# A change to a kernel

A Trainium2 kernel in raw Bass. Each change is traced through the code before it is run; then its result is given, and at the end why.

## The inputs

From the reference program:

~~~python
D_MODEL = 1024
BATCH = 1
SEQ = 512
DEPTH = 1
HEAD_DIM = 128
HEADS_PER_GROUP = 4
DILATION_GROUPS = ((128, 1), (512, 4), (2048, 16))
N_GROUPS = 3
ATT_WIDTH = HEADS_PER_GROUP * HEAD_DIM
QKV_WIDTH = N_GROUPS * ATT_WIDTH
BAND_BLOCK = 128
LRU_WIDTH = D_MODEL
LRU_BLOCKS = 16
LRU_BLOCK_DIM = LRU_WIDTH // LRU_BLOCKS
CONV_WIDTH = 4
LRU_C = 8.0
N_BRANCHES = 2
NORM_EPS = 1e-6
NEG_INF = -1e30
SPLIT_SIZES = (QKV_WIDTH, QKV_WIDTH, QKV_WIDTH, ATT_WIDTH, LRU_WIDTH, LRU_WIDTH, N_BRANCHES * D_MODEL)
IN_WIDTH = 3 * QKV_WIDTH + ATT_WIDTH + 2 * LRU_WIDTH + N_BRANCHES * D_MODEL
DEPTH_2 = 2
HEAD_DIM_2 = 64
GM_GROUPS = 4
GM_CHUNK = 128
GM_WIDTH = GM_GROUPS * HEAD_DIM_2
DA_HEADS = 4
DA_QK_DIM = HEAD_DIM_2 // 2
DA_V_DIM = HEAD_DIM_2
DA_QK_WIDTH = DA_HEADS * 2 * DA_QK_DIM
DA_WIDTH = DA_HEADS * DA_V_DIM
NSA_HEADS = 8
NSA_KV_GROUPS = 2
NSA_WIDTH = NSA_HEADS * HEAD_DIM_2
NSA_KV_WIDTH = NSA_KV_GROUPS * HEAD_DIM_2
CMP_LEN = 32
CMP_STRIDE = 16
SLC_LEN = 64
def setup_inputs(seed=0):
    out = dict(first_inputs(seed))
    for name, value in second_inputs(seed + 1).items():
        if name != "x":
            out[name + "_2"] = value
    return out
def setup_inputs(seed=0):
    import zlib
    import numpy as np
    out = dict(_drawn_inputs(seed))
    spreads = {}
    factors = {'b_mod': 4.075,
     'g_pre': 3.17,
     'conv_b': 6.705,
     'b_rg': 64.0,
     'b_ig': 52.069,
     'g_post': 3.913,
     'gm_ln_g_2': 8.0,
     'gm_b_s_2': 2.962,
     'da_lambda_2': 8.0,
     'da_sub_g_2': 6.299,
     'nsa_cmp_pe_2': 48.731}
    for name, (base, spread) in spreads.items():
        noise = np.random.default_rng([zlib.crc32(name.encode()), seed]).standard_normal(out[name].shape)
        drawn = base * np.exp(spread * noise) if base else spread * noise
        out[name] = __import__('jax').numpy.asarray(drawn.astype(out[name].dtype))
    for name, factor in factors.items():
        out[name] = (out[name] * factor).astype(out[name].dtype)
    return out
~~~

## The kernel

This version passes the check below. Parts that the changes do not touch are left out, as marked.

~~~python
import math
import numpy as np
import concourse.bass as bass
from concourse import mybir
F32 = mybir.dt.float32
F32R = mybir.dt.float32r
ALU = mybir.AluOpType
ACT = mybir.ActivationFunctionType
AX = mybir.AxisListType.X
NEG = -1.0e30
BIG = 3.0e38
EPS = 1e-6
# ... lines 13 to 69 left out
    def up(self, key, by=1):
        self.n += by
        self.new[key] = self.n
        return self.sem, by
# ... lines 74 to 77 left out
class Eng(Sig):
# ... lines 79 to 81 left out
    def up(self, key, lets=None):
        if lets is not None:
            self.let[lets] = (self.name, key)
        return super().up(key)
    def wait_ge(self, sig, key):
        v = sig.value(key)
        if v > self.seen.get(sig.name, 0):
            self.e.wait_ge(sig.sem, v)
            self.seen[sig.name] = v
class Banks:
    def __init__(self, tiles, old):
        self.t, self.turn, self.held, self.at, self.let = tiles, {}, [None] * 8, {}, old.get("let", {})
# ... lines 94 to 97 left out
        before, self.held[i], self.at[key] = self.held[i], key, i
# ... lines 99 to 107 left out
    def add(name, w, c0, n, k0=0, nk=NK, kind="split"):
# ... lines 109 to 206 left out
NSA_ITEMS = [(c, b, br) for c in range(4) for b in (3, 0, 2, 1) for br in range(2)]
ALL = (0, 1, 2, 3, 4, 5, 6, 7)
B_DENSE, B_AUX = (0, 1, 2, 3), (4, 5, 6, 7)
# ... lines 210 to 216 left out
def build(nc, A, out, old):
    new = {}
    pe, act, dve, pool, sp = (Eng(nc, e, n, old, new) for e, n in (
# ... lines 220 to 222 left out
    def sig(name):
        return Sig(nc, name, old, new)
    sb_at = [(nc.sbuf_base + 63) // 64 * 64]
    def sb(name, cols, dt=F32, at=None):
        off = sb_at[0] if at is None else at
        t = nc.alloc_sbuf_tensor_at(name, [128, cols], dt, offset=off)
        if at is None:
            sb_at[0] += cols * 4
        assert off + cols * 4 <= nc.sbuf_usable_end, (name, off)
        return t
    ps = Banks([nc.alloc_psum_tensor(f"bank{i}", [128, 512], F32) for i in range(8)], old)
    x = sb("x", NK * S)[:, :].rearrange("p (c s) -> p c s", c=NK)
    at_h = sb_at[0]
    h_hi, h_lo = (sb(n, NK * S, F32R)[:, :].rearrange("p (c s) -> p c s", c=NK) for n in ("h_hi", "h_lo"))
    at_a = sb_at[0]
# ... lines 238 to 241 left out
    cst, o = {}, 0
    for n in RES:
        cst[n] = res[:, o:o + RESW.get(n, 128)]
# ... lines 245 to 251 stand in the diff
    csil = small[:, 0:16]
    mod = [small[:, 16:40], small[:, 40:112], small[:, 112:184]]
    amul = small[:, 184:240]
    mu, hg, gp = amul[:, 16:24], amul[:, 24:32], amul[:, 8:16]
# ... lines 256 to 263 stand in the diff
    xs = [sb(f"xs{i}", 1024, at=at_h + 8192 + 4096 * i) for i in range(4)]
    vs = [sb("vs0", 128, at=at_h + 24576)] + [tmp[4][:, 128 * i:128 * i + 128] for i in (3, 0, 1, 2)]
    sqs = [sb(f"sqs{i}", 1024, at=at_h + 4096 * i) for i in range(2)]
    xn = [sb(f"xn{c}", 512, at=at_h + 16384 + 2048 * c) for c in range(NK)]
    msum = [sb(f"msum{q}", 512, at=phase0 + 32768 + 2048 * q) for q in range(2)] * 2
    cb = [sb(f"cb{k}", 128, at=phase0 + 32768 + 4096 + 512 * k) for k in range(NK)]
    mw = [sb(f"mw{q}", 4096, at=(at_a + 16384 * q) if q < 2 else (phase0 + 16384 * (q - 2)))[:, :].rearrange(
        "p (k n) -> p k n", k=NK) for q in range(4)]
    outin = sb("outin", NK * S, at=phase0)[:, :].rearrange("p (c s) -> p c s", c=NK)
    phase1 = phase0 + NK * S * 4
    here = carve(phase1)
    upad = [here(f"upad{i}", 516) for i in range(2)]
    uc, lsg = ([here(f"{n}{i}", 512) for i in range(4)] for n in ("uc", "sg"))
    la, ii = ([here(f"{n}{i}", 512) for i in range(2)] for n in ("la", "ii"))
    la += [sb(f"la{i}", 512, at=at_a + 2048 * (4 + i)) for i in (2, 3)]
    ii += [sb(f"ii{i}", 512, at=at_a + 16384 + 2048 * (4 + i)) for i in (2, 3)]
    wrg, wig = here("wrg", 1024), here("wig", 1024)
    here = carve(phase1)
    gm, q_a, k_a = here("gm", 1280), here("q_a", 1536), here("k_a", 1536)
    vf = sb("vf", 512, at=phase1 + 2048)
    qk2 = [[q_a, k_a], [sb("q_b", 1536, at=at_a + 8192), sb("k_b", 1536, at=at_a + 24576)]]
    vg = here("vv", 3 * 4 * 256)[:, :].rearrange("p (g t n) -> p g t n", g=3, t=4)
    Es = [here(f"E1_{i}", 512) for i in range(8)]
    ast, amx, atx = [here(f"ast{i}", 64) for i in range(2)], here("amx", 64), here("atx", 64)
    mg = [sb(f"mg{i}", 512, at=phase1 + 5120 + 2048 * i) for i in range(6)]
    rs2 = mg[0]
    here = carve(phase0)
    l2t = here("l2t", 1024 + 64)
    NC_, NS_, CC, CS = l2t[:, 0:512], l2t[:, 512:1024], l2t[:, 1024:1056], l2t[:, 1056:1088]
    pcT = sb("pcT", 1024, at=phase0)
    gmb, wsT = here("gmb", 256), here("wsT", 512)
# ... lines 295 to 305 stand in the diff
    lamt = here("lamt", 200)
# ... lines 307 to 312 stand in the diff
    xa = sb("xa", 1024, at=at_a)
    gmu = sb("gmu", 1024, at=at_a + 16384)
    gx = sb("gx", 1024, at=at_a + 16384)
    dat = sb("dat", 1024, at=at_a + 4096)
    dq = sb("dq", 1024, at=at_a + 16384 + 4096)
    dk = sb("dk", 1024, at=at_a + 8192)
    DE = E5 + [sb(f"E2_{7 + i}", 512, at=at_a + 16384 + 8192 + 2048 * i) for i in range(2)] + exs[1:]
    swaps = [sb(f"swap{i}", 512, at=at_a + 16384 * i + 12288) for i in range(2)]
    groups = vector_rows(A)
    vcol, col, vspan = {}, 0, []
    for g in groups:
# ... lines 324 to 327 left out
        vspan.append((first, col))
    assert col <= 480
    def V(name, a=0, n=None):
        c0, m = vcol[name]
        return vec[:, c0 + a:c0 + (m if n is None else a + n)]
    units = weight_units()
    names = list(units)
    index = {n: i for i, n in enumerate(names)}
    split = [i for i, n in enumerate(names) if units[n][3] != "raw"]
    extra = {index[n] for n in names if n[0] == "dq" or n[0] == "g" and n[2] == 0 and n[1] != ("f", 0, 0)}
    place_of, prior, holder = {index["wo", 2]: 3, index["wo", 3]: 4}, {}, [None] * 5
    w_his += [sb("w_hi3", 2048, F32R, at=phase1 + 17408), sb("w_hi4", 2048, F32R, at=at_a + 8192)]
# ... lines 340 to 368 left out
    def sp_raw(limit):
        while upto["sp"] <= min(limit, len(names) - 1):
            i = upto["sp"]
            parts, nk, n, kind = units[names[i]]
            if i >= 2:
                if i - 2 in place_of:
                    sp.wait_ge(w_lo, (i - 2, halves(i - 2) - 1))
                else:
                    sp.wait_ge(pe, unit_end[names[i - 2], 0])
            for part, o0, w, *at_k in parts:
                k0, k1 = (at_k[0], at_k[0] + part[4]) if at_k else (0, nk)
                nc.sync.dma_start(view(raw[i % 2], nk, n)[:, k0:k1, o0:o0 + w], wview(*part)).then_inc(
# ... lines 381 to 390 left out
    def act_w(name, ahead=1, last=1):
        for i, h in due("act", name, ahead, last):
# ... lines 393 to 397 left out
            if i in extra and names[i][0] == "g" and names[i][1][2]:
                act.wait_ge(pe, ("ns", names[i][1][1], 31, 1))
# ... lines 400 to 404 left out
            nc.scalar.activation(o, r, ACT.Copy).then_inc(*w_hi.up((i, h)))
    def dve_w(name, ahead=1, last=1):
        for i, h in due("dve", name, ahead, last):
            dve.wait_ge(w_hi, (i, h))
            o, r = half(w_los[place_of[i]], i, h)
            nc.vector.tensor_tensor(o, r, half(w_his[place_of[i]], i, h)[0].bitcast(F32), ALU.subtract).then_inc(
# ... lines 411 to 494 left out
    def acc_key(st, i):
        j, k0, nk = pieces[st][i]
        return "acc", st, j, k0 + nk - 1
    def sp_ada(st, i):
        j, k0, nk = pieces[st][i]
# ... lines 500 to 502 left out
        if same:
            sp.wait_ge(dve, acc_key(st, same[-1]))
        elif st == ("f", 1, 0):
            sp.wait_ge(dve, acc_key(("f", 0, 1), i - 4))
        nc.sync.dma_start(view(t, nk, 512), wview(w, c0, 512, k0, nk)).then_inc(*landed.up((st, i), 16))
    def dve_ada(st, i):
        j, k0, nk = pieces[st][i]
# ... lines 510 to 553 left out
    COLS = (H0, H1, FULL)
# ... lines 555 to 561 left out
    def dve_nacc(st, c, hv):
        dve.wait_ge(act, ("sq", st, c, hv))
        dve.wait_ge(dve, PREV)
        nc.vector.tensor_tensor(nacc[:, COLS[hv]], nacc[:, COLS[hv]], tmp[(c - 1) % 3][:, COLS[hv]], ALU.add).then_inc(
# ... lines 566 to 577 left out
    def act_rstd(st, hv, key, lets, rstd=rstd):
        cols = COLS[hv]
        act.wait_ge(pe, key)
        ln_exp()
        nc.scalar.activation(rstd[:, cols], ps.of(lets)[:, cols], ACT.Ln, scale=1.0 / D, bias=eps_c).then_inc(
            *act.up(("ln", st, hv), lets=lets))
        act.wait_ge(act, PREV)
        nc.scalar.activation(rstd[:, cols], rstd[:, cols], ACT.Exp, scale=-0.5).then_inc(*act.up(("rstd", st, hv)))
    def act_modulate(st, hv, add, h_free, between=None):
        cols = COLS[hv]
        for c in range(NK):
# ... lines 589 to 592 left out
            nc.scalar.activation(h_hi[:, c, cols], y, ACT.Identity, bias=add[:, c:c + 1]).then_inc(*act.up(("hh", st, hv, c)))
            for f in (between or {}).get(c, ()):
                f()
    def dve_modulate(st, hv, mul, add, between=None, rstd=rstd):
        cols = COLS[hv]
        def low(c):
            dve.wait_ge(act, ("hh", st, hv, c))
            nc.vector.scalar_tensor_tensor(h_lo[:, c, cols], tmp[c % 4][:, cols], add[:, c:c + 1],
                                           h_hi[:, c, cols].bitcast(F32), ALU.add, ALU.subtract).then_inc(
                                               *dve.up(("h", st, hv, c)))
        for c in range(NK):
            if c == 0:
                dve.wait_ge(act, ("rstd", st, hv))
# ... lines 606 to 616 left out
    def act_split(key, c, src, by):
        act.wait_ge(dve, by)
        nc.scalar.activation(a_hi[:, c, :], src, ACT.Copy).then_inc(*act.up(("ah",) + key))
    def dve_split(key, c, src):
        dve.wait_ge(act, ("ah",) + key)
        nc.vector.tensor_tensor(a_lo[:, c, :], src, a_hi[:, c, :].bitcast(F32), ALU.subtract).then_inc(*dve.up(("a",) + key))
# ... lines 623 to 676 left out
    def sp_start():
# ... lines 678 to 689 left out
        sp.wait_ge(pool, "wg0")
# ... lines 691 to 697 left out
    def pe_vectors(g):
# ... lines 699 to 701 left out
        turn(t[:, 0:n], vs[g][0:n, 0:128]).then_inc(*pe.up(("vec", g)))
    def dve_vectors(g):
        a, b = vspan[g]
        dve.wait_ge(pe, ("vec", g))
        nc.vector.tensor_copy(vec[:, a:b], ps.of(("vec", g))[:, 0:b - a]).then_inc(*dve.up(("vec", g), lets=("vec", g)))
# ... lines 707 to 717 left out
    def pe_rstd():
        t = bank(("nrm", "b1"), (7,))
        pe.wait_ge(dve, "diag")
        nc.tensor.matmul(t[:, :], ones, nacc[:, :], start=True, stop=True).then_inc(*pe.up(("nrm", "b1")))
# ... lines 722 to 731 left out
    def pe_norm(st, hv):
        t = bank(("nrm", st, hv), F_AUX)
        pe.wait_ge(dve, ("nx", hv, NK - 1))
        nc.tensor.matmul(t[:, COLS[hv]], ones, nacc[:, COLS[hv]], start=True, stop=True).then_inc(*pe.up(("nrm", st, hv)))
# ... lines 736 to 852 left out
        at = 424 + 4 * (q % 2)
# ... lines 854 to 903 left out
        elif func in (ACT.Silu, ACT.Sigmoid, ACT.Tanh, ACT.Sqrt, ACT.Gelu_apprx_tanh):
            tables[0] = None
        return func
    def pe_gates_of(c):
        br, bi = bank(("br", c), B_AUX), bank(("bi", c), B_AUX)
# ... lines 909 to 1028 left out
        for ks in ((4, 5), (6, 7)):
# ... lines 1030 to 1382 left out
    def value_rows(e, key):
# ... lines 1384 to 1387 left out
        if e is act:
            nc.scalar.activation(o, src, ACT.Copy).then_inc(*act.up(key, lets=t))
# ... lines 1390 to 1420 left out
    def act_attention():
        att = None
        for s, name, j, done in att_sequence():
# ... lines 1424 to 1426 left out
            for m in range(4 if name[0] == "pa" else 2):
# ... lines 1428 to 1432 left out
                if name[0] == "qk" and m == 0:
# ... lines 1434 to 1439 left out
                    nc.scalar.activation(att_q(qk2[jh % 2][0][:, g * 512:g * 512 + 512], g), att_from(ps.of(key)[:, :], g),
                                         ACT.Copy).then_inc(*act.up(("q", jh, g), lets=key))
# ... lines 1442 to 1444 left out
                elif name[0] == "v" and m == 1:
                    act.wait_ge(pe, key)
                    nc.scalar.activation(vg[:, name[2], 2:4, :], ps.of(key)[:, :].rearrange("p (t n) -> p t n", t=2),
                                         ACT.Copy).then_inc(*act.up(name + (1,), lets=key))
# ... lines 1449 to 1468 left out
    def dve_attention():
        att = None
        for s, name, j, done in att_sequence():
# ... lines 1472 to 1474 left out
            for m in range(4 if name[0] == "pa" else 2):
# ... lines 1476 to 1484 left out
                if name[0] == "qk" and m == 1:
# ... lines 1486 to 1489 left out
                    kd, src = qk2[jh % 2][1][:, g * 512:g * 512 + 512], ps.of(key)[:, :]
                    if g:
                        kd, src = att_q(kd, g), att_from(src, g)
                    nc.vector.tensor_copy(kd, src).then_inc(*dve.up(("k", jh, g), lets=key))
# ... lines 1494 to 1519 left out
    def sp_attention():
        sp.wait_ge(dve, acc_key("b", 6))
# ... lines 1522 to 1525 left out
    def pe_out():
        us = {}
        for hv in range(2):
            for q in range(4):
                if hv == 0:
                    us[q] = unit(("wo", q))
                if (hv, q) == (0, 0):
                    dense(("wo", q), [(("wo", c, hv), bank(("wo", c, hv), W_DENSE)) for c in range(2)], us[q], 0, H, NK,
                          lambda k: pe.wait_ge(dve, ("h", "wo", 0, k)), cols=COLS[hv])
# ... lines 1535 to 1542 left out
    def act_wo(c, hv):
        cols = COLS[hv]
# ... lines 1545 to 1548 left out
        nc.scalar.activation(outin[:, c, cols], ps.of(("wo", c, hv))[:, cols], ACT.Copy, scale=gp[:, c:c + 1]).then_inc(
# ... lines 1550 to 1552 left out
        nc.scalar.activation(o[:, cols], ps.of(("wo", c, hv))[:, cols], ACT.Square).then_inc(
            *act.up(("sq", "b2", c, hv), lets=("wo", c, hv)))
    def act_out():
        for c in range(NK):
# ... lines 1557 to 1559 left out
            nc.scalar.activation(h_hi[:, c, :], outin[:, c, :], ACT.Copy).then_inc(*act.up(("hh", "wo", 0, c)))
# ... lines 1561 to 1579 left out
    def dve_wo_split(c):
        dve.wait_ge(act, ("hh", "wo", 0, c))
        nc.vector.tensor_tensor(h_lo[:, c, :], outin[:, c, :], h_hi[:, c, :].bitcast(F32), ALU.subtract).then_inc(
            *dve.up(("h", "wo", 0, c)))
    def dve_x(hv, between):
        cols = COLS[hv]
        def add(c):
            dve.wait_ge(dve, ("on", hv, c))
            nc.vector.tensor_tensor(x[:, c, cols], x[:, c, cols], outin[:, c, cols], ALU.add).then_inc(
                *dve.up(("xo", hv, c)))
        dve.wait_ge(act, ("rstd", "b2", hv))
        for c in range(NK):
            dve.wait_ge(act, ("z", c, hv))
            nc.vector.tensor_tensor(outin[:, c, cols], outin[:, c, cols], rstd[:, cols], ALU.mult).then_inc(
# ... lines 1594 to 1620 left out
    def pe_first(st, units_, ring):
        us = [(name, unit(name), [(key, bank(key, ring)) for key in keys]) for name, keys in units_]
        for hv in range(2):
            for name, u, fills in us:
# ... lines 1625 to 1633 left out
                dense(name, fills if hv else [(None, t) for _, t in fills], u, 0, H, NK,
                      lambda k: pe.wait_ge(dve, ("h", st, hv, k)), cols=COLS[hv], hook=hook)
# ... lines 1636 to 1712 left out
        add = md[:, 48 * i:48 * i + 8]
# ... lines 1714 to 1753 left out
    def dve_ffn(st):
# ... lines 1755 to 1757 left out
        add = md[:, k * 8:k * 8 + 8]
# ... lines 1759 to 1762 left out
        for n, name in ffn_units(st):
# ... lines 1764 to 1779 left out
            elif name[0] == "d":
# ... lines 1781 to 1783 left out
                elif (g, q) != (2, 3):
# ... lines 1785 to 1792 left out
    def sp_ffn(st):
        b4 = before(st)
        for n, name in ffn_units(st):
            sp_raw(index[name] + 2)
            for j in ([0, 1] if n == 0 else [n + 1]):
                if j < len(pieces[st]):
                    if j == 0:
                        if b4 is None:
                            sp.wait_ge(pe, ("wo", 7, 1))
                        elif b4[0] == "m":
                            sp.wait_ge(pe, ended(("o2", b4[1], 1)))
                    sp_ada(st, j)
    ld_da, ld_l2, ld_lam, ld_w2 = sig("da_in"), sig("l2_in"), sig("lam_in"), sig("w2_in")
# ... lines 1806 to 1811 stand in the diff
        return tmp[p % 2 * 2], tmp[p % 2 * 2 + 1]
    def rope_where(l, p):
        if p < 4:
            t = dat[:, 0:512], dat[:, 512:1024]
        else:
            t = NC_, NS_
        every = slice(0, 128)
        if p < 2:
# ... lines 1820 to 1830 stand in the diff
            act.wait_ge(dve, ("rd", l, p - 2))
        nc.scalar.activation(pair(p)[0][:, :], ps.of(key)[:, :], ACT.Copy).then_inc(*act.up(("rq", l, p), lets=key))
    def sp_rope(l, p):
        n = 16 if p < 4 else 32
        sp.wait_ge(act, ("rq", l, p))
        for r in range(0, 128, n):
            o = r ^ n
            nc.sync.dma_start(swaps[p % 2][r:r + n, :], pair(p)[0][o:o + n, :]).then_inc(*swap_in[p % 2].up((l, p), 16))
    def dve_rope(l, p):
        (cos, sin), dsts = rope_where(l, p)
        q0, q1 = pair(p)
        dve.wait_ge(ld_da if p < 4 else ld_l2, l)
        dve.wait_ge(act, ("rq", l, p))
        nc.vector.tensor_tensor(q1[:, :], q0[:, :], cos, ALU.mult).then_inc(*dve.up(("rc", l, p)))
        q0 = swaps[p % 2]
# ... lines 1846 to 1854 stand in the diff
    def pe_da(l):
        od = [None]
        def step(s):
            if s < 16:
                c, b, par = DA_ITEMS[s]
                w = (b + 1) * 128
                for m in range(2):
                    t = bank(("ds", l, s, m), M_SC)
                    pe.wait_ge(dve, ("rd", l, 3))
                    r = slice((par * 2 + m) * 32, (par * 2 + m) * 32 + 32)
# ... lines 1865 to 1867 left out
            if 0 <= n < 16 and n % 2 == 0:
# ... lines 1869 to 1880 left out
                m.then_inc(*pe.up(("dav", l, n + 1)))
# ... lines 1882 to 1889 left out
            if s in (12, 20):
# ... lines 1891 to 1893 left out
                nc.tensor.matmul(t[:, :], cst["bones"], nacc[:, :], start=True, stop=True).then_inc(*pe.up(("db", l, c)))
# ... lines 1895 to 1900 left out
    def act_da_copy(l, n):
# ... lines 1902 to 1905 left out
        if n >= 4:
            act.wait_ge(pe, ("dav", l, (n - 4) // 2 * 2 + 1))
        nc.scalar.activation(da_P[n % 4][:, 0:w], ps.of(("dt", l, n))[:, 0:w], ACT.Copy).then_inc(
            *act.up(("dp", l, n), lets=("dt", l, n)))
    def dve_da(l):
# ... lines 1911 to 1926 left out
        for s in range(22):
# ... lines 1928 to 1946 left out
            if s in (17, 21):
# ... lines 1948 to 1950 left out
                nc.vector.scalar_tensor_tensor(nacc[:, :], o, lv[:, 7:8], rstd[:, :], ALU.mult, ALU.mult).then_inc(
# ... lines 1952 to 1954 left out
    def act_da(l):
        def first_map(n):
# ... lines 1957 to 1960 left out
            nc.scalar.activation(E0, E0, ACT.Copy, scale=sts[n][:, 2:3]).then_inc(*act.up(("dk", l, n)))
        for s in range(22):
# ... lines 1963 to 1977 left out
            if s in (11, 19):
                c = s // 19
                o = dat[:, c * 512:c * 512 + 512]
                act.wait_ge(pe, ("dav", l, 8 * c + 7))
                nc.scalar.activation(o, ps.of(("od", l, c))[:, :], ACT.Copy).then_inc(*act.up(("do", l, c), lets=("od", l, c)))
# ... lines 1983 to 1985 left out
                nc.scalar.activation(nacc[:, :], o, ACT.Square).then_inc(*act.up(("dsq", l, c)))
            if s in (12, 20):
                c = s // 20
                act.wait_ge(pe, ("db", l, c))
                nc.scalar.activation(rstd[:, :], ps.of(("db", l, c))[:, :], use(ACT.Ln), scale=1.0 / 64, bias=eps_c).then_inc(
                    *act.up(("dln", l, c), lets=("db", l, c)))
                act.wait_ge(act, PREV)
                nc.scalar.activation(rstd[:, :], rstd[:, :], use(ACT.Exp), scale=-0.5).then_inc(*act.up(("drs", l, c)))
# ... lines 1994 to 2030 left out
    def act_hidden(l, m):
        t = ps.of(("hb", l, m))
        act.wait_ge(pe, ("hb", l, m))
        nc.scalar.activation(hsum[0:64, :], t[64:128, 0:256], ACT.Copy).then_inc(*act.up(("h1", l, m)))
# ... lines 2035 to 2056 left out
    def act_hidden_turn(l, m):
        act.wait_ge(pe, ("ht", l, m))
        nc.scalar.activation(hid[m][:, :], ps.of(("ht", l, m))[:, 0:128], ACT.Copy).then_inc(
# ... lines 2060 to 2069 left out
    def act_kc(l):
        act.wait_ge(pe, ("hk", l))
        nc.scalar.activation(lamt[:, 0:64], ps.of(("hk", l))[:, 0:64], ACT.Copy).then_inc(*act.up(("ka", l), lets=("hk", l)))
    def pe_kc_turn(l):
        t = bank(("kr", l), M_ROPE)
        pe.wait_ge(act, ("ka", l))
        nc.tensor.matmul(t[:, 0:64], cst["R64"], lamt[:, 0:64], start=True, stop=True).then_inc(*pe.up(("kr", l)))
    def dve_kc(l):
        def g2(a):
            return a.rearrange("p (g c) -> p g c", g=2)
        ka, kb, kc = lamt[:, 0:64], lamt[:, 64:128], lamt[:, 128:192]
        cb, sb2 = (t.unsqueeze(1).to_broadcast((128, 2, 32)) for t in (CC, CS))
        dve.wait_ge(ld_l2, l)
        dve.wait_ge(act, ("ka", l))
        nc.vector.tensor_tensor(g2(kb), g2(ka), cb, ALU.mult).then_inc(*dve.up(("kb", l)))
        dve.wait_ge(pe, ("kr", l))
# ... lines 2086 to 2096 stand in the diff
        pe.wait_ge(act, ("hid", l, 1))
        for g in range(2):
            for hc in range(2):
                for q in range(4):
# ... lines 2101 to 2104 left out
    def dve_vc(l):
        at4 = (128, 2, 4, 64)
        dve.wait_ge(pe, ("hv", l))
        nc.vector.tensor_tensor(VB[:, :].rearrange("p (g q d) -> p g q d", g=2, q=4),
                                ps.of(("hv", l))[:, 0:128].rearrange("p (g d) -> p g d", g=2).unsqueeze(2).to_broadcast(at4),
                                cst["quad"].unsqueeze(1).unsqueeze(3).to_broadcast(at4), ALU.mult).then_inc(
                                    *dve.up(("vb", l), lets=("hv", l)))
    def pe_cs(l, b):
# ... lines 2113 to 2121 stand in the diff
        lC = stl[b % 2][:, 0:8]
        ca = cst["ca"][:, b * 32:b * 32 + 32].unsqueeze(1).to_broadcast((128, 8, 32))
        dve.wait_ge(pe, ("ct", l, b - 1) if b else ("dt", l, 13))
# ... lines 2125 to 2130 left out
        nc.vector.tensor_tensor(e3, e3, lC.unsqueeze(2).to_broadcast((128, 8, 32)), ALU.subtract).then_inc(
# ... lines 2132 to 2147 left out
        nc.vector.tensor_tensor(e3, e3, lC.unsqueeze(2).to_broadcast((128, 8, 32)), ALU.mult).then_inc(
            *dve.up(("cn", l, b)))
    def act_pc(l, b):
        act.wait_ge(pe, ("ct", l, b))
        if b == 0:
            act.wait_ge(dve, ("rd", l, 9))
            act.wait_ge(dve, ("kc", l, 1))
        nc.scalar.activation(pcT[:, :].rearrange("p (g s) -> p g s", g=2)[:, :, b * 128:b * 128 + 128],
                             ps.of(("ct", l, b))[:, 0:256].rearrange("p (g s) -> p g s", g=2), ACT.Copy).then_inc(
                                 *act.up(("pc", l, b), lets=("ct", l, b)))
    def nsa_E(s, par):
        return (E5[0:6] + exs)[2 * (s % 4) + par]
    def nsa_P(s, par):
        return tmp[3 + 2 * (s % 2) + par]
    EC = E5[6]
    def pe_nsa(l):
# ... lines 2164 to 2169 left out
                                    start=start, stop=True, skip_group_check=not start)
        def scores(s):
            c, b, br = NSA_ITEMS[s]
# ... lines 2173 to 2185 stand in the diff
                t = bank(("nt", l, n, par), N_TR)
                pe.wait_ge(dve, ("nn", l, n, par))
                for i in range(b + 1):
                    m = turn(t[:, i * 128:i * 128 + 128], nsa_E(n, par)[:, i * 128:i * 128 + 128])
                m.then_inc(*pe.up(("nt", l, n, par)))
        def values(n):
            c, b, br = NSA_ITEMS[n]
# ... lines 2193 to 2201 left out
            for i in range(b + 1):
                v = vsw[:, i * 256 + br * 128 + g * 64:i * 256 + br * 128 + g * 64 + 64]
# ... lines 2204 to 2263 left out
    def nsa_copy(e, l, n):
        if not 0 <= n < 32:
            return
        par = 1 if e is act else 0
# ... lines 2268 to 2272 left out
        if e is act:
            act.wait_ge(dve, ("rd", l, 9))
            nc.scalar.activation(pt, src, ACT.Copy).then_inc(*act.up(("np", l, n, par), lets=("nt", l, n, par)))
        else:
            nc.vector.tensor_copy(pt, src).then_inc(*dve.up(("np", l, n, par), lets=("nt", l, n, par)))
    def oc_done(l, c):
        return ("oc", l, 0) if c == 0 else ("nv", l, 8 * c + 7)
    OC_STEP = (12, 20, 28, 35)
    def dve_nsa(l):
        def smallest(s):
            c, b, br = NSA_ITEMS[s]
            w = (b + 1) * 128
            for par in range(2):
                st = sts[2 * (s % 8) + par]
                if s >= 4:
                    dve.wait_ge(pe, ("nt", l, s - 4, par))
                dve.wait_ge(pe, ("ns", l, s, par))
                nc.vector.tensor_tensor_reduce(nsa_E(s, par)[:, 0:w], ps.of(("ns", l, s, par))[:, 0:w],
                                               cst["C"][:, 512 - w:512], -NSC, BIG, ALU.add, ALU.min,
                                               st[:, 0:1]).then_inc(*dve.up(("nm", l, s, par), lets=("ns", l, s, par)))
        def norm(n):
            c, b, br = NSA_ITEMS[n]
            w = (b + 1) * 128
            both = small[:, 384 + 8 * (n % 8):392 + 8 * (n % 8)].rearrange("p (a f) -> p a f", a=2)
            dve.wait_ge(act, ("ne", l, n, 1))
            nc.vector.reciprocal(both[:, :, 2:3], both[:, :, 1:2]).then_inc(*dve.up(("nr", l, n)))
            for par in range(2):
                st, q = sts[2 * (n % 8) + par], b * 24 + (2 * c + par) * 3 + 1 + br
# ... lines 2301 to 2304 left out
        for s in range(36):
# ... lines 2306 to 2338 left out
            if s in OC_STEP:
                c = OC_STEP.index(s)
                dve.wait_ge(act, ("ah", ("m", l), 4 + c))
                nc.vector.tensor_tensor(a_lo[:, 4 + c, :], ps.of(("oc", l, c))[:, :], a_hi[:, 4 + c, :].bitcast(F32),
                                        ALU.subtract).then_inc(*dve.up(("a", ("m", l), 4 + c), lets=("oc", l, c)))
            for tb2, s0 in ((0, 8), (1, 9)):
# ... lines 2345 to 2348 left out
                if s == s0:
# ... lines 2350 to 2354 left out
                    nc.vector.tensor_tensor(v3, v3, mb, ALU.subtract).then_inc(*dve.up(("g3", l, tb2)))
# ... lines 2356 to 2365 left out
    def act_nsa(l):
        for s in range(36):
            if s == 2:
                act_ce(l, 1)
            if s < 32:
                c, b, br = NSA_ITEMS[s]
# ... lines 2372 to 2376 left out
            if s == 6:
                act.wait_ge(pe, ("bs", l))
                nc.scalar.activation(gmb[:, :], ps.of(("bs", l))[:, 0:256], ACT.Copy).then_inc(*act.up(("gmb", l), lets=("bs", l)))
# ... lines 2380 to 2388 left out
            if s == 5:
                act.wait_ge(pe, ("wt", l))
                act.wait_ge(dve, ("vb", l))
                nc.scalar.activation(wsT[:, :], ps.of(("wt", l))[:, :], ACT.Copy).then_inc(*act.up(("wt", l), lets=("wt", l)))
            if s in OC_STEP:
                c = OC_STEP.index(s)
                act.wait_ge(pe, oc_done(l, c))
                nc.scalar.activation(a_hi[:, 4 + c, :], ps.of(("oc", l, c))[:, :], ACT.Copy).then_inc(
# ... lines 2397 to 2485 left out
    def act_dv(l, tb):
# ... lines 2487 to 2490 left out
        nc.scalar.activation(dvn[:, tb * 256:tb * 256 + 256], ps.of(key)[:, 0:256], ACT.Copy).then_inc(
# ... lines 2492 to 2497 left out
    def act_vv(l):
        act.wait_ge(pe, ("vv", l, 1))
        nc.scalar.activation(vsw[:, 512:1024], ps.of(("vv", l, 1))[:, :], ACT.Copy).then_inc(
            *act.up(("vsw", l, 1), lets=("vv", l, 1)))
    def dve_vv(l):
        dve.wait_ge(pe, ("vv", l, 0))
        nc.vector.tensor_copy(vsw[:, 0:512], ps.of(("vv", l, 0))[:, :]).then_inc(
            *dve.up(("vsw", l, 0), lets=("vv", l, 0)))
    def act_xa(l, m):
        key = ("xa", l, m)
        act.wait_ge(pe, key)
        for g in range(2):
            for par in range(2):
                q = m * 512 + g * 256
                fin = (g, par) == (1, 1)
                nc.scalar.activation(xa[par * 64:par * 64 + 64, q:q + 256], ps.of(key)[g * 64:g * 64 + 64, par:512:2],
                                     ACT.Copy).then_inc(*act.up(key if fin else key + (g, par), lets=key if fin else None))
    def act_mixer(l):
        st, b4 = ("m", l), ("f", l, 0)
        add = mod[1 + l][:, 24:32]
# ... lines 2518 to 2532 left out
        da = act_da(l)
        def steps(n):
            for _ in range(n):
# ... lines 2536 to 2560 stand in the diff
            pass
        act_vv(l)
        act_hidden(l, 1)
# ... lines 2564 to 2567 left out
        for m in range(2):
# ... lines 2569 to 2571 left out
            act.wait_ge(dve, ("rd", l, 9))
            if m == 0:
                nc.scalar.activation(tmp[1][:, :], ps.of(("gv", l, 0))[:, :], ACT.Copy).then_inc(
# ... lines 2575 to 2603 left out
    def dve_mixer(l):
        st, b4 = ("m", l), ("f", l, 0)
        md = mod[1 + l]
        add, gain = md[:, 24:32], md[:, 40:48]
# ... lines 2608 to 2620 left out
        nc.vector.scalar_tensor_tensor(lv[:, 4:5], lv[:, 2:3], lam_init, lv[:, 3:4], ALU.add, ALU.subtract).then_inc(
# ... lines 2622 to 2634 left out
        def steps(n):
            for _ in range(n):
                next(da, None)
        steps(3)
        dve_w(("nq", l, 0), 2, 0)
        steps(1)
        dve_rope(l, 4)
# ... lines 2642 to 2658 stand in the diff
        dve_hidden_silu(l, 0)
        dve_w(("kk", l), 2, 0)
        steps(1)
        dve_rope(l, 8)
# ... lines 2663 to 2672 stand in the diff
            pass
        dve_cn(l, 0)
        nsa = dve_nsa(l)
# ... lines 2676 to 2697 left out
        dve_nacc(nxt, 3, 2)
        dve_tail(st, nxt, gain)
    def pool_mixer(l):
# ... lines 2701 to 2717 stand in the diff
        sp.wait_ge(pe, ("t", b4, 7, 1))
        nc.sync.dma_start(dat[:, :], A["k_da"]).then_inc(*ld_da.up(l, 16))
        if plan[b4]:
            sp.wait_ge(dve, acc_key(b4, -1))
        nc.sync.dma_start(lamt[:, 0:128], A["da_lambda_2"][l:l + 1].rearrange("o a b -> o (a b)").to_broadcast(
# ... lines 2723 to 2727 left out
        swap_after = {("dk", l): (0, 1), ("xa", l): (2, 3), ("nq", l, 0): (4, 5), ("nq", l, 1): (6, 7), ("kk", l): (8, 9)}
        for n in names[index["dk", l]:index["vv", l]]:
            sp_raw(index[n] + 2)
            for p in swap_after.get(n, ()):
                sp_rope(l, p)
        sp_cross(l)
        nc.sync.dma_start(tmp[2][:, :], A["gm_w_s_2"][l].rearrange("g t s -> t g s")).then_inc(*ld_ws.up(l, 16))
# ... lines 2735 to 2740 stand in the diff
        i = tb * 2 + hf
        queue.dma_start(out[0, tb * 128:tb * 128 + 128, hf * 512:hf * 512 + 512], end_slot(i)[:, :]).then_inc(
            *outs[i].up(0, 16))
    def pe_columns(hv):
# ... lines 2745 to 2749 left out
        for tb in (2 * hv, 2 * hv + 1):
            cols = slice(tb * 128, tb * 128 + 128)
            nc.tensor.matmul(t[:, tb:tb + 1], nacc[:, cols], ones[:, 0:1], start=True, stop=False)
            m = nc.tensor.matmul(t[:, tb:tb + 1], sq7[:, cols], ones[:, 0:1], start=False, stop=True)
# ... lines 2754 to 2770 left out
    def act_columns(hv):
        act.wait_ge(pe, ("nrm", "end", hv))
        cols = slice(2 * hv, 2 * hv + 2)
        nc.scalar.activation(fin_rs[:, cols], ps.of(("nrm", "end", hv))[:, cols], ACT.Ln, scale=1.0 / D, bias=eps_c).then_inc(
            *act.up(("ln", "end", hv), lets=("nrm", "end", hv)))
        act.wait_ge(act, PREV)
        nc.scalar.activation(fin_rs[:, cols], fin_rs[:, cols], ACT.Exp, scale=-0.5).then_inc(*act.up(("rstd", "end", hv)))
    def act_finish(tb, hf):
        key = ("out", tb, hf)
        act.wait_ge(pe, key)
        act.wait_ge(act, ("rstd", "end", tb // 2))
# ... lines 2782 to 2799 left out
    def dve_end():
        b4 = ("f", 1, 1)
        def gain(c, hv=None):
            cols = FULL if hv is None else COLS[hv]
            dve.wait_ge(act, ("sq", "end", c, 2 if hv is None else hv))
            nc.vector.tensor_scalar(x[:, c, cols], x[:, c, cols], V("final_g", c, 1), None, ALU.mult).then_inc(
                *dve.up(("fin", c) if hv is None else ("fin", hv, c)))
        def finish(tb, hf):
            key = ("out", tb, hf)
            dve.wait_ge(pe, key)
            dve.wait_ge(act, ("rstd", "end", tb // 2))
# ... lines 2811 to 2832 left out
    def sp_end():
        for tb in (0, 1, 3):
            for hf in range(2):
                sp.wait_ge(dve if tb % 2 else act, ("out", tb, hf))
                out_dma(nc.sync, tb, hf)
        for o_ in outs:
            sp.wait_ge(o_, 0)
# ... lines 2840 to 2910 left out
~~~

## The check

Each version is built for the chip and then run in the instruction-level simulator with its race detector on. The run must end, and the outputs must be finite and agree with the reference within bounds. A version can fail by a data race, a semaphore race, a deadlock, NaN or inf, wrong values, a read of memory that it has not written, or a refusal by the build. The simulator fills memory that was never written with NaN and refuses most reads of bytes that still belong to an earlier tile.

## Change 1, to the kernel above

~~~diff
--- before.py
+++ after.py
@@ -245,7 +245,10 @@
         o += RESW.get(n, 128)
     ident, ones = cst["ident"], cst["ones"]
     tmp = [sb(f"tmp{i}", 512) for i in range(5)]
-    vec, small, rstd, nacc = sb("vec", 480), sb("small", 512), sb("rstd", 512), sb("nacc", 512)
+    vec, small = sb("vec", 480), sb("small", 512)
+    at_rstd = sb_at[0]
+    rstd, nacc = sb("rstd", 512), sb("nacc", 512)
+    at_flip = sb_at[0]
     flip, qpart = sb("flip", 512), sb("qpart", 192)
     phase0 = sb_at[0]
     eps_c = small[:, 448:449]
@@ -256,8 +259,8 @@
     sq7 = tmp[4]
     def carve(start):
         place = [start]
-        def here(name, cols):
-            t = sb(name, cols, at=place[0])
+        def here(name, cols, dt=F32):
+            t = sb(name, cols, dt, at=place[0])
             place[0] += (cols * 4 + 63) // 64 * 64
             return t
         return here
@@ -295,11 +298,12 @@
     dvn = here("dvn", 1024)
     w_his.append(sb("w_hi2", 2048, F32R, at=phase0 + 4352 + 1024 + 2048 + 4096))
     w_los.append(sb("w_lo2", 2048, F32R, at=phase0 + 4352 + 1024 + 2048 + 4096 + 8192))
-    nq = here("nq", 2048)
-    ks, kw = here("ks", 1024), here("kw", 1024)
+    kh = [sb(n, 1024, F32R, at=phase0 + 4352 + 1024 + 2048 + 4096 + 8192 + 4096 * i) for i, n in enumerate(("ksh", "kwh"))]
+    qab = [sb("qa", 2048, F32R, at=phase0 + 4352 + 1024 + 2048 + 4096)]
+    here("qk", 4096)
     at_swf = phase0 + 4352 + 1024 + 2048 + 4096 + 16384
     vsw = here("vsw", 1024)
-    kcz = here("kcz", 128)
+    kc_hi, kc_lo = [here(n, 64, F32R)[:, :] for n in ("kc_hi", "kc_lo")]
     VB = here("VB", 512)
     hid, hsum = [here(f"hid{i}", 128) for i in range(2)], here("hsum", 256)
     gates = here("gates", 96)
@@ -307,6 +311,9 @@
     lv = lamt[:, 192:200]
     E5 = [here(f"E2_{i}", 512) for i in range(7)]
     tmp += [here(f"tmp{i}", 512) for i in (5, 6)]
+    qab.append(here("qb", 2048, F32R))
+    kl = [[sb(f"kl{i}{j}", 512, F32R, at=o) for j, o in enumerate(at)]
+          for i, at in enumerate(((at_flip, phase0 + 4352 + 1024 + 2048), (at_rstd, phase0 + 4352 + 1024 + 2048 + 2048)))]
     exs = [sb(f"ex{i}", 512, at=at_a + 16384 * i + 14336) for i in range(2)]
     stl = [small[:, 248 + 16 * i:264 + 16 * i] for i in range(2)]
     sts = [small[:, 384 + 4 * i:388 + 4 * i] for i in range(16)]
@@ -1806,6 +1813,7 @@
     ld_ws, ld_bs = sig("ws_in"), sig("bs_in")
     swap_in = [sig(f"swap{i}_in") for i in range(2)]
     cross_in = [sig(f"cross{i}_in") for i in range(2)]
+    cross_low_in = [sig(f"cross_low{i}_in") for i in range(2)]
     PAIR = {("dq", 0): 0, ("dq", 1): 1, ("dk", 0): 2, ("dk", 1): 3, ("n0", 0): 4, ("n0", 1): 5, ("n1", 0): 6,
             ("n1", 1): 7, ("kk", 0): 8, ("kk", 1): 9}
     def pair(p):
@@ -1820,11 +1828,29 @@
             d = [(every, dq[:, p * 512:p * 512 + 512])]
         elif p < 4:
             d = [(every, dk[:, (p - 2) * 512:(p - 2) * 512 + 512])]
-        elif p < 8:
-            d = [(every, nq[:, (p - 4) * 512:(p - 4) * 512 + 512])]
         else:
-            d = [(every, (ks, kw)[p - 8][:, 0:512])]
+            d = [(every, pair(p)[1][:, :])]
         return t, d
+    def high_of(p, par):
+        r = slice(par * 64, par * 64 + 64)
+        if p < 8:
+            return qab[par][r, (p - 4) * 512:(p - 4) * 512 + 512]
+        return kh[p - 8][r, par * 512:par * 512 + 512]
+    def act_high(l, p):
+        act.wait_ge(dve, ("rx", l, p))
+        for par in range(2):
+            nc.scalar.activation(high_of(p, par), pair(p)[1][par * 64:par * 64 + 64, :], ACT.Copy).then_inc(
+                *act.up(("rh", l, p) if par else ("rh", l, p, 0)))
+    def dve_low_part(l, p):
+        dve.wait_ge(act, ("rh", l, p))
+        for par in range(2):
+            r = slice(par * 64, par * 64 + 64)
+            if p < 8:
+                o = qab[par][64 - par * 64:128 - par * 64, (p - 4) * 512:(p - 4) * 512 + 512]
+            else:
+                o = kl[p - 8][0][r, :]
+            nc.vector.tensor_tensor(o, pair(p)[1][r, :], high_of(p, par).bitcast(F32), ALU.subtract).then_inc(
+                *dve.up(("rd", l, p) if par else ("rd", l, p, 0)))
     def act_rope(l, key, p):
         act.wait_ge(pe, key)
         if p >= 2:
@@ -1846,9 +1872,8 @@
         dve.wait_ge(swap_in[p % 2], (l, p))
         nc.vector.tensor_tensor(q0[:, :], q0[:, :], sin, ALU.mult).then_inc(*dve.up(("rs", l, p)))
         dve.wait_ge(dve, PREV)
-        for i, (r, d) in enumerate(dsts):
-            nc.vector.tensor_tensor(d, q0[r, :], q1[r, :], ALU.add).then_inc(
-                *dve.up(("rd", l, p) if i == len(dsts) - 1 else ("rd", l, p, i)))
+        for r, d in dsts:
+            nc.vector.tensor_tensor(d, q0[r, :], q1[r, :], ALU.add).then_inc(*dve.up(("rd" if p < 4 else "rx", l, p)))
     DSC, NSC = 32.0 ** -0.5, 0.125
     def da_E(n, m):
         return DE[(2 * n + m) % len(DE)]
@@ -2086,11 +2111,13 @@
         nc.vector.tensor_tensor(g2(kc), g2(ps.of(("kr", l))[:, 0:64]), sb2, ALU.mult).then_inc(
             *dve.up(("kcs", l), lets=("kr", l)))
         dve.wait_ge(dve, PREV)
-        dve.wait_ge(pool, ("zn", l))
-        for par in range(2):
-            r = slice(par * 64, par * 64 + 64)
-            nc.vector.tensor_tensor(kcz[r, par * 64:par * 64 + 64], lamt[r, 64:128], lamt[r, 128:192], ALU.add).then_inc(
-                *dve.up(("kc", l, par)))
+        nc.vector.tensor_tensor(kb, kb, kc, ALU.add).then_inc(*dve.up(("kc", l, 0)))
+    def act_kc_high(l):
+        act.wait_ge(dve, ("kc", l, 0))
+        nc.scalar.activation(kc_hi, lamt[:, 64:128], ACT.Copy).then_inc(*act.up(("kch", l)))
+    def dve_kc_low(l):
+        dve.wait_ge(act, ("kch", l))
+        nc.vector.tensor_tensor(kc_lo, lamt[:, 64:128], kc_hi.bitcast(F32), ALU.subtract).then_inc(*dve.up(("kc", l, 1)))
     def pe_vc(l):
         t = bank(("hv", l), N_AUX)
         pe.wait_ge(ld_w2, l)
@@ -2113,9 +2140,12 @@
         t = bank(("cs", l, b), (M_SC[0:1], M_TR, N_AUX, N_AUX)[b])
         pe.wait_ge(dve, ("kc", l, 1))
         for c in range(4):
-            kz = kcz[:, :].rearrange("p (a g c) -> p a g c", a=2, g=2)[:, :, c // 2, :]
-            m = nc.tensor.matmul(t[:, c * 64:c * 64 + 64].rearrange("p (a c) -> p a c", a=2),
-                                 nq[:, c * 512 + b * 128:c * 512 + b * 128 + 128], kz, start=True, stop=True)
+            g = slice(c // 2 * 32, c // 2 * 32 + 32)
+            for par in range(2):
+                r, o = slice(par * 64, par * 64 + 64), t[:, c * 64 + par * 32:c * 64 + par * 32 + 32]
+                q = qab[par][:, c * 512 + b * 128:c * 512 + b * 128 + 128]
+                nc.tensor.matmul(o, q, kc_hi[:, g], start=True, stop=False)
+                m = nc.tensor.matmul(o, q[r, :], kc_lo[r, g], start=False, stop=True)
         m.then_inc(*pe.up(("cs", l, b)))
     def dve_cm(l, b):
         e3 = EC[:, 0:256].rearrange("p (h c) -> p h c", h=8)
@@ -2173,13 +2203,15 @@
             w, g = (b + 1) * 128, c // 2
             pe.wait_ge(dve, ("rd", l, 9))
             pe.wait_ge(cross_in[br], l)
+            pe.wait_ge(cross_low_in[br], l)
             t = [bank(("ns", l, s, par), N_SC) for par in range(2)]
+            q = [qab[par][:, c * 512 + b * 128:c * 512 + b * 128 + 128] for par in range(2)]
+            for par in range(2):
+                nc.tensor.matmul(t[par][:, 0:w], q[par], kh[br][:, g * 512:g * 512 + w], start=True, stop=False)
             for par in range(2):
                 r = slice(par * 64, par * 64 + 64)
-                k0 = (g ^ par) * 512
-                nc.tensor.matmul(t[par][:, 0:w], nq[r, c * 512 + b * 128:c * 512 + b * 128 + 128],
-                                 (ks, kw)[br][r, k0:k0 + w], start=True, stop=True).then_inc(
-                                     *pe.up(("ns", l, s, par)))
+                nc.tensor.matmul(t[par][:, 0:w], q[par][r, :], kl[br][g ^ par][r, 0:w], start=False, stop=True).then_inc(
+                    *pe.up(("ns", l, s, par)))
         def turns(n):
             b = NSA_ITEMS[n][1]
             for par in range(2):
@@ -2536,25 +2568,35 @@
                 next(da, None)
         for i in range(2):
             steps(1)
+            if i:
+                act_high(l, 5)
             act_rope(l, ("nq", l, i, 0), 4 + 2 * i)
             steps(1)
             act_w(("nq", l, i), 2)
             steps(1)
             act_rope(l, ("nq", l, i, 1), 5 + 2 * i)
-            steps(2)
+            steps(2 if i else 1)
+            act_high(l, 4 + 2 * i)
+            steps(0 if i else 1)
         act_hidden(l, 0)
         steps(1)
+        act_high(l, 7)
         act_rope(l, ("kk", l, 0), 8)
         act_hidden_silu(l, 0)
         steps(1)
         act_w(("kk", l), 2)
         steps(1)
         act_rope(l, ("kk", l, 1), 9)
-        steps(4)
+        steps(2)
+        act_high(l, 8)
+        steps(1)
+        act_high(l, 9)
+        steps(1)
         act_hidden_turn(l, 0)
         steps(2)
         act_kc(l)
         steps(2)
+        act_kc_high(l)
         act_w(("vv", l), 2)
         act_ce(l, 0)
         for _ in da:
@@ -2642,17 +2684,23 @@
         dve_w(("nq", l, 0), 2)
         steps(1)
         dve_rope(l, 5)
-        steps(3)
+        dve_low_part(l, 4)
+        steps(1)
+        dve_low_part(l, 5)
+        steps(2)
         dve_w(("nq", l, 1), 2, 0)
         steps(1)
         dve_rope(l, 6)
         dve_w(("nq", l, 1), 2)
         steps(1)
         dve_rope(l, 7)
+        dve_low_part(l, 6)
         dve_hidden(l, 0)
         gx1 = dve_gx(l, 1)
         for i in range(3):
             steps(1)
+            if i == 0:
+                dve_low_part(l, 7)
             next(gx1)
         for _ in gx1:
             pass
@@ -2663,10 +2711,14 @@
         dve_w(("kk", l), 2)
         steps(1)
         dve_rope(l, 9)
-        steps(5)
+        dve_low_part(l, 8)
+        steps(1)
+        dve_low_part(l, 9)
+        steps(4)
         dve_vv(l)
         dve_kc(l)
         dve_w(("vv", l), 2)
+        dve_kc_low(l)
         steps(1)
         dve_cm(l, 0)
         for _ in da:
@@ -2701,17 +2753,25 @@
         b4 = ("f", l, 0)
         if plan[b4]:
             pool.wait_ge(dve, acc_key(b4, -1))
-        nc.gpsimd.memset(kcz[:, :], 0.0).then_inc(*pool.up(("zn", l)))
         pool.wait_ge(ld_ws, l)
         w4 = tmp[2][:, :].rearrange("p (g s) -> p g s", g=4)
         for g in range(4):
             nc.gpsimd.tensor_tensor(w4[:, g, :], w4[:, g, :], cst["tril"], ALU.mult).then_inc(*pool.up(("tril", l, g)))
     def sp_cross(l):
-        for n, kd in enumerate((ks, kw)):
-            sp.wait_ge(dve, ("rd", l, 8 + n))
+        for n in range(2):
+            sp.wait_ge(act, ("rh", l, 8 + n))
+            for par in range(2):
+                r, o = slice(64 - par * 64, 128 - par * 64), slice(par * 64, par * 64 + 64)
+                nc.sync.dma_start(kh[n][r, par * 512:par * 512 + 512].bitcast(F32),
+                                  kh[n][o, par * 512:par * 512 + 512].bitcast(F32)).then_inc(
+                    *cross_in[n].up(l, 16))
+        sp.wait_ge(dve, ("rd", l, 9))
+    def sp_cross_low(l):
+        sp.wait_ge(pe, ("dav", l, 15))
+        for n in range(2):
             for par in range(2):
                 r, o = slice(par * 64, par * 64 + 64), slice(64 - par * 64, 128 - par * 64)
-                nc.sync.dma_start(kd[r, 512:1024], kd[o, 0:512]).then_inc(*cross_in[n].up(l, 16))
+                nc.sync.dma_start(kl[n][1][r, :].bitcast(F32), kl[n][0][o, :].bitcast(F32)).then_inc(*cross_low_in[n].up(l, 16))
     def sp_mixer(l):
         b4 = ("f", l, 0)
         sp_raw(index["dq", l] + 2)
@@ -2735,6 +2795,8 @@
         nc.sync.dma_start(tmp[0][0:1, 0:512], A["gm_b_s_2"][l:l + 1].rearrange("o g t -> o (g t)")).then_inc(*ld_bs.up(l, 16))
         for n in names[index["vv", l]:index["o2", l, 1] + 1]:
             sp_raw(index[n] + 2)
+            if n == ("vv", l):
+                sp_cross_low(l)
     outs = [sig(f"out{i}") for i in range(8)]
     fin_rs = rstd[:, 0:4]
     def out_dma(queue, tb, hf):
~~~

### Trace

1. Hunks in order.
 - Layout: `at_rstd` and `at_flip` record the offsets of `rstd` and `flip`. `carve` takes a dtype.
 - `nq`, `ks`, `kw` become `qab`, `kh` and the pad `qk`. `kcz` becomes `kc_hi` and `kc_lo`. `qb` and `kl` are new.
 - `cross_low_in` is a new semaphore pair.
 - Rope: the result goes to `pair(p)[1]` under key `rx`; `act_high` (`rh`) and `dve_low_part` (`rd`) split it.
 - kc: the sum goes to `kb`, then a high and a low part. The pool memset `zn` and its wait both go.
 - `pe_cs` and `scores`: two matmuls accumulate per output.
 - `act_mixer` and `dve_mixer`: new calls between the DA steps.
 - `sp_cross` waits on `rh`. `sp_cross_low` is new, run at `vv`.

2. Offsets. The carve is l2t 4352, gmb 1024, wsT 2048, dvn 4096, giving 11520. `qa` covers 11520–19712; `ksh` and `kwh` cover 19712–27904. The pad of 16384 bytes covers exactly these, where 8192+4096+4096 stood, and `at_swf` agrees. kc_hi plus kc_lo is 512 bytes, as `kcz` was. `qb` adds 8192 bytes; the total cannot be formed from the printed lines.

3. `kl`: `kl[0]` is `flip` and `dvn[:, 0:512]`; `kl[1]` is `rstd` and `dvn[:, 512:1024]`. Each is 2048 bytes, so sizes fit. Two tenants of `dvn` and of `rstd` need tracing (steps 6 and 7).

4. Are the split operands complete? `qab[0]` holds high rows 0–63 from `high_of` and low rows at 64–127 from `o = qab[par][64 - par * 64:...]`; `qab[1]` is mirrored. Against `kh` with both halves filled, the first matmul gives qh·kh + ql·kh, and the second adds qh·kl on the 64 high rows. `kh[p-8][r, par*512]` is written by ACT and the other half by the DMA. For c//2 = g, `kl[br][g ^ par][r]` matches the old `k0 = (g ^ par) * 512`. In `pe_cs` the start of par 1 clears has_written bits after par 0's pair has finished, so nothing is lost. The arithmetic closes.

5. Do the new waits deadlock? Steps taken so far, DVE: 5 before `dve_rope(5)`, then low 4; 6 then low 5; 10 then low 6; 11 then low 7; 15 then low 8; 16 then low 9. ACT: high 4 after 4, high 5 after 6, high 6 after 10, high 7 after 11, high 8 after 15, high 9 after 16. Each high part follows an `rx` issued no later, and ACT's steps need DVE steps already issued. The reuse of `pair(p)[1]` by p+2 follows low p: rope 6 after low 4, rope 7 after low 5, rope 8 after low 6, rope 9 after low 7. `act_kc_high` comes after 21 ACT steps, while DVE waits there after 20; ACT's step 20 shows a wait on `("db", l, 1)`, from PE. No cycle appears in the printed lines.

6. `dvn` against `kl[*][1]`: `sp.wait_ge(pe, ("dav", l, 15))` is the last value product (16 items, 0 to 15), so its readers have finished. This closes.

7. `rstd` against `kl[1][0]`. `dve_low_part(l, 9)` writes `kl[1][0]`, the bytes of `rstd`. Is `rstd` idle then? Both mixers' steps total 21 before the closing `for _ in da`, which fits `range(22)` with one yield per s. `act_da` writes `rstd` at s 12 and 20: `nc.scalar.activation(rstd[:, :], ps.of(("db", l, c))...Ln`, then Exp in place. `dve_da` reads it at s 17 and 21: `scalar_tensor_tensor(nacc, o, lv[:, 7:8], rstd, ...)`. Low 9 runs on DVE after s = 15 and before s = 16. It waits on `("rh", l, 9)`, which ACT issues after its own s = 15, thus after the s = 12 Exp. So the first chunk's rstd is replaced by the low part of K before s = 17 reads it. That damages the values.

8. What follows for `kl[1][0]`? ACT at s = 20 writes Ln and Exp into the same bytes, destroying the low part that NSA wants. The copy `nc.sync.dma_start(kl[n][1]..., kl[n][0]...)` with n = 1 reads all of these bytes. What orders it against ACT's s = 20?
 - SP waits on `dav` 15, then issues the DMAs.
 - ACT at s = 19 also waits for `("dav", l, 8 * 1 + 7)` = 15, then copies `od` and squares into `nacc`; PE multiplies by `bones` and counts `db`; ACT then writes Ln and Exp.
 - So both branches start from `dav` 15, and neither waits for the other.

9. Does SP get order elsewhere? Before `sp_cross_low`, `sp_raw(index vv + 2)` waits for the unit at vv: its low weights, or its last matmul. `act_w` and `dve_w` run two units ahead, so the low part of vv appears to be made around nq 1 or kk, before ACT's s = 20. The unit table and `due` are left out, so this is likely rather than fixed. `sp_cross` waits on `rd` 9, which is earlier than s = 20 on ACT. No printed wait names `drs` or `dln` of chunk 1 on SP. In the other direction, ACT's s = 20 shows no wait on `cross_low_in`. The DMA skill page states that a DMA is complete only at its full semaphore count, so issue alone protects nothing.

10. PE's reads of `kl[1][0]`: `pe_cs` waits on `("kc", l, 1)`, whose chain passes `kch` on ACT after s = 20, so that side probably has order, but the bytes are wrong.

11. Remaining places. Cross semaphores take two DMAs each and are waited by key, so the full 32 is asked for. `kc_lo` is written before `("kc", l, 1)`. The memset of `kcz` and the `zn` wait were removed together. Operands of the subtractions start in one quadrant per instruction on the input side.

12. Weighing. Sharing `rstd` is certain from the printed lines: DVE destroys chunk 0's scale, ACT destroys the K low part. Those would give wrong values at the comparison. Before that comparison, the detector should meet the unordered pair: SP's DMA read of `kl[1][0]` against ACT's Ln and Exp into `rstd` at s = 20, both released by `dav` 15. The forecast is a data race, with wrong values as the alternative if a left-out wait orders the pair.

Verdict before the run: it fails with a data race (chance of passing: 6 in 100).

### Result

The version read memory that it had not written, or went out of bounds.

~~~text
RuntimeError: Attempt to read data for sbuf tensor rstd_68 (id: 25) accessed memory that's potentially conflicting with
  - kl10_179 (line 228, 
~~~

## Why change 1 failed

Another version passed the same check. Against the failing version (the hunks that bear on the fault; 5 others are left out):

~~~diff
--- before.py
+++ after.py
@@ -245,9 +245,7 @@
         o += RESW.get(n, 128)
     ident, ones = cst["ident"], cst["ones"]
     tmp = [sb(f"tmp{i}", 512) for i in range(5)]
-    vec, small = sb("vec", 480), sb("small", 512)
-    at_rstd = sb_at[0]
-    rstd, nacc = sb("rstd", 512), sb("nacc", 512)
+    vec, small, rstd, nacc = sb("vec", 480), sb("small", 512), sb("rstd", 512), sb("nacc", 512)
     at_flip = sb_at[0]
     flip, qpart = sb("flip", 512), sb("qpart", 192)
     phase0 = sb_at[0]
@@ -313,7 +311,7 @@
     tmp += [here(f"tmp{i}", 512) for i in (5, 6)]
     qab.append(here("qb", 2048, F32R))
     kl = [[sb(f"kl{i}{j}", 512, F32R, at=o) for j, o in enumerate(at)]
-          for i, at in enumerate(((at_flip, phase0 + 4352 + 1024 + 2048), (at_rstd, phase0 + 4352 + 1024 + 2048 + 2048)))]
+          for i, at in enumerate(((at_flip, phase0 + 4352 + 1024 + 2048), (at_a + 12288, phase0 + 4352 + 1024 + 2048 + 2048)))]
     exs = [sb(f"ex{i}", 512, at=at_a + 16384 * i + 14336) for i in range(2)]
     stl = [small[:, 248 + 16 * i:264 + 16 * i] for i in range(2)]
     sts = [small[:, 384 + 4 * i:388 + 4 * i] for i in range(16)]
@@ -2309,7 +2311,7 @@
             nc.vector.tensor_copy(pt, src).then_inc(*dve.up(("np", l, n, par), lets=("nt", l, n, par)))
     def oc_done(l, c):
         return ("oc", l, 0) if c == 0 else ("nv", l, 8 * c + 7)
-    OC_STEP = (12, 20, 28, 35)
+    OC_STEP = (12, 20, 32, 35)
     def dve_nsa(l):
         def smallest(s):
             c, b, br = NSA_ITEMS[s]
~~~

The rule is in the stated check and in the message: most reads through one tensor's name are refused when their bytes belong to another. The layout put `kl[1][0]` at `at_rstd`, the bytes of `rstd`.

The printed DVE calls make 16 steps before `dve_low_part(l, 9)`, so likely s = 15 is done. That call writes all of `kl10` through `o = kl[p - 8][0][r, :]`. ACT's Ln and Exp for chunk 0 ran at s = 12, and `("rh", l, 9)` orders them before this write. At s = 17 DVE reads `rstd[:, :]` in the `scalar_tensor_tensor` into `nacc`, and the simulator finds `kl10` there. The message names both tensors but not the instruction, so that pair is likely.

The repair moves `kl[1][0]` to `at_a + 12288`, the bytes of `swaps[0]`, last used by pair 8. `OC_STEP` 28 becomes 32, likely because `a_hi[:, 6, :]` covers these bytes while scores up to s = 31 still read them; the base of `a_hi` is not printed. This cures the overlap.

A chip would be harmed (not run): chunk 0 would be scaled by low parts of K, and ACT's s = 20 would then overwrite those low parts. In the old kernel `rstd` had no second tenant there.

The trace in hindsight. Step 7 found the cause, but ended at "That damages the values". It never set the read at s = 17 against the stated check, which refuses most reads of bytes that belong to another tile. The two names, `rstd` and `kl10`, were printed, so a refusal was due before any comparison of outputs.

Step 12 then ranked wrongly. It put the pair of SP's copy and ACT's Ln at s = 20 first, although step 12 itself called the sharing of `rstd` certain and the printed step counts put the s = 17 read after low 9 on the same engine, while step 9 itself left the order on SP open.

The race of step 8 was not shown by the run. The passing version does not have it, since `kl[1][0]` no longer lies in `rstd`. Step 6 closed only the `dvn` half of the layout.

The step counts of 16 on both engines recount correctly.

To carry over. When a new tensor is laid over an existing buffer, list that buffer's later reads under its old name across the interleaved steps. Such a read after the new tenant's write, with no write under the old name between them, is in most cases refused by this check before its wrong value can be compared.
